# A change to a kernel

A Trainium2 kernel in raw Bass. Each change is traced through the code before it is run; then its result is given, and at the end why.

## The inputs

From the reference program:

~~~python
D_MODEL = 1024
BATCH = 1
SEQ = 256
DEPTH = 1
POOL_WINDOWS = (2, 4, 8, 16)
POOL_GROUPS = 4
POOL_GROUP_DIM = 128
POOL_WIDTH = POOL_GROUPS * POOL_GROUP_DIM
ATTN_HEADS = 8
ATTN_HEAD_DIM = 128
ATTN_WIDTH = ATTN_HEADS * ATTN_HEAD_DIM
KV_DIM = ATTN_HEAD_DIM
IDX_HEADS = 4
IDX_DIM = 64
TOPK_MAX = 256
Q_BLOCK = 128
N_BUCKETS = 32
MAX_DISTANCE = 128
N_MEM = 256
MEM_HEADS = 4
MEM_HEAD_DIM = 128
MEM_WIDTH = MEM_HEADS * MEM_HEAD_DIM
D_FF = -(-8 * D_MODEL // (3 * 256)) * 256
EPS = 1e-6
IN_SPLITS = (POOL_WIDTH, ATTN_WIDTH, KV_DIM, KV_DIM, IDX_HEADS * IDX_DIM, IDX_DIM, IDX_HEADS, D_MODEL, D_MODEL)
IN_WIDTH = sum(IN_SPLITS)
DEPTH_2 = 2
N_A_LAYERS = DEPTH_2 // 2
N_B_LAYERS = DEPTH_2 - N_A_LAYERS
DN_ALPHA = (2.0 * DEPTH_2) ** 0.25
DN_BETA = (8.0 * DEPTH_2) ** -0.25
LN_EPS = 1e-5
FFN_DIM = int(math.ceil(8 * D_MODEL / 3 / 256)) * 256
SGU_HIDDEN = 4 * D_MODEL
SGU_HALF = SGU_HIDDEN // 2
SGU_GROUPS = 8
SGU_GROUP_DIM = SGU_HALF // SGU_GROUPS
def setup_inputs(seed=0):
    out = dict(first_inputs(seed))
    for name, value in second_inputs(seed + 1).items():
        if name != "x":
            out[name + "_2"] = value
    return out
def setup_inputs(seed=0):
    import zlib
    import numpy as np
    out = dict(_drawn_inputs(seed))
    spreads = {}
    factors = {'norm_mix_post': 3.62,
     'pool_scale': 3.472,
     'norm_mem_pre': 4.209,
     'norm_mem_kv': 2.9,
     'norm_mem_post': 4.056,
     'norm_ffn_pre': 3.812,
     'norm_ffn_post': 16.072,
     'rel_table_2': 4.115,
     'sgu_ln_g_2': 8.0,
     'sgu_ln_b_2': 51.23,
     'sgu_b_s_2': 4.786,
     'cmp_b1_2': 24.293}
    for name, (base, spread) in spreads.items():
        noise = np.random.default_rng([zlib.crc32(name.encode()), seed]).standard_normal(out[name].shape)
        drawn = base * np.exp(spread * noise) if base else spread * noise
        out[name] = jnp.asarray(drawn.astype(out[name].dtype))
    for name, factor in factors.items():
        out[name] = (out[name] * factor).astype(out[name].dtype)
    return out
~~~

## The kernel

This version passes the check below. Parts that the changes do not touch are left out, as marked.

~~~python
from contextlib import ExitStack
import numpy as np
import concourse.bass as bass
from concourse import mybir
F32 = mybir.dt.float32
F32R = mybir.dt.float32r
I32 = mybir.dt.int32
ALU = mybir.AluOpType
ACT = mybir.ActivationFunctionType
AX_X = mybir.AxisListType.X
P = 128
D = 1024
S = 256
KD = D // P
# ... lines 15 to 22 left out
EPS1, EPS2 = 1e-6, 1e-5
ALPHA = 4.0 ** 0.25
UNIT = 2048
RING = 3
C_POOL, C_Q, C_K, C_QI, C_KI, C_GATE = 0, 512, 1536, 1792, 2048, 2116
V_PSCALE, V_B1, V_PE, V_BS, V_END = 0, 4, 8, 40, 48
K_ID, K_HOT, K_TRI, K_ICNT, K_BLK, K_CMASK, K_END = 0, 128, 640, 896, 960, 964, 996
# ... lines 30 to 44 left out
    for tb in range(2):
# ... lines 46 to 48 left out
def build(nc, A, out):
    ctx = ExitStack()
    with ctx:
        def sb(name, shape, dt=F32):
            return ctx.enter_context(nc.sbuf_tensor(name, shape, dt))
        def sem(name):
            return ctx.enter_context(nc.semaphore(name))
        raw = sb("raw", [P, RING, UNIT])
        minus_half = sb("minus_half", [P, 1])
        warm = sb("warm", [P, 16])
        whi = sb("whi", [P, RING, UNIT], F32R)
        wlo = sb("wlo", [P, RING, UNIT], F32R)
        st_hi = sb("st_hi", [P, 16, S], F32R)
        st_lo = sb("st_lo", [P, 16, S], F32R)
        hid_hi = sb("hid_hi", [P, 2, S], F32R)
        hid_lo = sb("hid_lo", [P, 2, S], F32R)
        silu = sb("silu", [P, 2, FC])
        hidden = sb("hidden", [P, 2, FC])
# ... lines 67 to 72 stand in the diff
        sumsq = sb("sumsq", [P, 24])
        first_half = sb("first_half", [P, 14])
        stats = sb("stats", [P, 2, 24])
        mv = sb("mv", [P, 2, 2])
        meansq = sb("meansq", [P, 48])
        rstd = sb("rstd", [P, 48])
        top8 = sb("top8", [P, 8])
        rowmax = sb("rowmax", [P, 6, 4])
        negmax = sb("negmax", [P, 3, 4])
        rowsum = sb("rowsum", [P, 6, 4])
# ... lines 83 to 87 left out
        ident = con[:, K_ID:K_ID + P]
# ... lines 89 to 162 left out
        ws_loaded = sem("ws_loaded")
        sgu_gb_loaded = sem("sgu_gb_loaded")
        cmp_w2_loaded = sem("cmp_w2_loaded")
# ... lines 166 to 172 stand in the diff
        wlo_ready = sem("wlo_ready")
        w_used = sem("w_used")
        bank_full = [sem(f"bank_full{b}") for b in range(8)]
        bank_read = [sem(f"bank_read{b}") for b in range(8)]
        hi_rounded = sem("hi_rounded")
        sumsq_ready = sem("sumsq_ready")
        var_ready = sem("var_ready")
        rstd_ready = sem("rstd_ready")
        xn_ready = sem("xn_ready")
        res_ready = sem("res_ready")
# ... lines 183 to 202 left out
        even_scored = sem("even_scored")
        prob_end_ready = sem("prob_end_ready")
        cmp_p_ready = sem("cmp_p_ready")
        act_step = sem("act_step")
# ... lines 207 to 212 stand in the diff
        def slot_view(s, kt):
            return raw[:, s, :].rearrange("p (k c) -> p k c", k=kt)
        def rows(w, k0, kt, c0, cols):
            return w[k0 * P:(k0 + kt) * P, c0:c0 + cols].rearrange("(k p) c -> p k c", p=P)
        def unit(w, k0, kt, c0, cols):
            s = len(unit_loads) % RING
            dst = raw[:, s, 0:kt * cols].rearrange("p (k c) -> p k c", k=kt)
# ... lines 220 to 293 left out
        split_no = {}
        splits = [0]
        def plan(key, bank, split=False, times=1, unit=None):
            use[key] = (bank, fills[bank])
            fills[bank] += times
            if unit is None:
                signal[key] = (bank_full[bank], signals[bank] + 1)
                signals[bank] += times
            else:
                signal[key] = (w_used, unit + 1)
            if split:
                plan_split(key, times)
        def plan_split(key, times=1):
# ... lines 307 to 320 left out
        def plan_ffn(n):
            plan(("up", n, 0), 4, times=FSTEPS)
            plan(("up", n, 1), 5, times=FSTEPS, unit=first["ffn", n] + 1)
            plan(("hid", n), 6, split=True, times=FSTEPS - 1)
            for tb in range(2):
                plan(("hid_last", n, tb), 6 + tb, split=True)
            for tb, h in ((0, 0), (0, 1), (1, 0)):
                plan(("y", ("ffn", n), tb, h), 2 * tb + h)
# ... lines 329 to 334 stand in the diff
        plan("widx", 5)
        plan("kv", 1, unit=first["kv"])
        for j, b in enumerate((2, 3, 4)):
# ... lines 338 to 422 left out
        def bank(key):
            return ps[:, use[key][0], :]
        def full(key, i=0):
            s, n = signal[key]
            return s, n + i
        def read(key, i=0):
            b, n = use[key]
            return bank_read[b], n + 1 + i
        def is_full(key):
            return bank_full[use[key][0]], 1
        def is_read(key):
            return bank_read[use[key][0]], 1
        NORM_ORDER = ["mix", "mem", ("ffn", 0), ("ffn", 1), "sgu", ("ffn", 2), ("ffn", 3), "nsa", ("ffn", 4)]
        RES = {name: 4 * i for i, name in enumerate(NORM_ORDER)}
        XN = {name: 4 * i for i, name in enumerate(["mix", "mem", "merged", "memq", "ffn0"])}
        GB0 = {name: 16 * (i + 1) for i, name in enumerate(NORM_ORDER)}
        GB1 = {name: 16 * (i + 1) for i, name in enumerate(["mem", "memq", "ffn0"] + NORM_ORDER[3:])}
        SQ_ORDER = [("mix", 0), ("mix", 1), ("mem", 0), ("mem", 1)]
# ... lines 441 to 444 left out
        VAR_ORDER = [(name, tb) for name in (("ffn", 1), "zv", "sgu", ("ffn", 2), ("ffn", 3), "nsa", ("ffn", 4))
                     for tb in range(2)]
        VAR = {key: i for i, key in enumerate(VAR_ORDER)}
        RS = {key: i for i, key in enumerate(SQ_ORDER + VAR_ORDER)}
        HALVED = {0: 1, 1: 2, first["ffn", 0] + 1: 3}
        BY_POOL = set()
        for name in ("sgv", ("ffn", 2), "v2", "k2", ("ffn", 4)):
            BY_POOL |= {first[name], first[name] + 1}
        def half_ready(name, tb, h):
            if name == "merged":
                return xn_ready, XN[name] + 2 * h + tb + 1
            if name in XN:
# ... lines 457 to 462 stand in the diff
        @block.sync
        def _(sp):
            def load_x(tb):
                sp.dma_start(res[:, tb, :], A["x"][0, tb * P:tb * P + P, :]).then_inc(x_loaded[tb], 16)
            def load_first(u):
                for h, (dst, src) in enumerate(unit_loads[u]):
                    sp.dma_start(dst, src).then_inc(first_loaded[2 * u + h], 16)
# ... lines 470 to 476 stand in the diff
            def slot_free(u):
                sp.wait_ge(wlo_ready, u - 2)
            def load_up(n, i, half, u, s):
                slot_free(u)
                dst = raw[:, s, :].rearrange("p (k g c) -> p k g c", k=4, g=2)
                for g in range(2):
                    w = SWIGLU[n][g][512 * half:512 * half + 512, bass.ds(FC * i, FC)]
                    sp.dma_start(dst[:, :, g, :], w.rearrange("(k p) c -> p k c", p=P)).then_inc(raw_loaded[s], 16)
            def load_down(n, i, u, s):
# ... lines 486 to 488 left out
                for h in range(2):
                    sp.dma_start(dst[:, h:h + 1, :], w[:, h:h + 1, :]).then_inc(raw_loaded[s], 16)
            def step(n, i, u0):
                for half in range(2):
                    u, s, _ = at(u0 + 2 + half, i - 1)
                    load_up(n, i, half, u, s)
                u, s, _ = at(u0 + 4, i - 1)
                load_down(n, i - 1, u, s)
            u = 2
            ffn = 0
            while u < UNITS:
                if unit_loads[u] is not None:
                    if u >= RING:
                        slot_free(u)
                    for dst, src in unit_loads[u]:
                        sp.dma_start(dst, src).then_inc(raw_loaded[u % RING], 16)
                    if u == 2:
                        sp.dma_start(con[:, K_ID + P:], A["shape_consts"][:, K_ID + P:]).then_inc(const_loaded, 16)
                        sp.dma_start(vec[:, :], A["vectors"]).then_inc(const_loaded, 16)
# ... lines 508 to 518 left out
            for tb in range(2):
                for h in range(2):
                    sp.wait_ge(*half_ready("out", tb, h))
                    sp.dma_start(out[0, tb * P:tb * P + P, 512 * h:512 * h + 512],
                                 res[:, tb, 512 * h:512 * h + 512]).then_inc(out_stored, 16)
            sp.wait_ge(out_stored, 64)
        @block.tensor
        def _(pe):
# ... lines 527 to 534 left out
            def weights(u, kt, cols):
                pe.wait_ge(wlo_ready, u + 1)
# ... lines 537 to 539 left out
            def features(u, tiles, k0=0, st=None):
                w = weights(u, KD, unit_len[u] // KD)
                for t, (c, o) in enumerate(tiles):
                    for k in range(KD):
                        if st is not None and t == 0 and k % 4 == 0:
                            wait_st(st, k // 4)
# ... lines 546 to 557 left out
            def turn_st(name, src, tb, q):
# ... lines 559 to 564 left out
                mm.then_inc(*is_full(key))
# ... lines 566 to 570 left out
            def wait_st(name, q):
                for tb in range(2):
                    pe.wait_ge(*read(("st", name, tb, q)))
            def by_block(parts, st=None, src=None, ahead=None, beside=None, each=None):
# ... lines 575 to 581 left out
                for tb in range(2):
# ... lines 583 to 586 left out
                    for u, kt, cols, k0, outs, keys, start, stop in parts:
# ... lines 588 to 593 left out
                        for k1 in range(0, kt, step):
# ... lines 595 to 598 left out
                            if halved and k1 == 0:
                                pe.wait_ge(half_hi_ready, HALVED[u])
                            else:
                                pe.wait_ge(whi_ready, u + 1)
                            if st is not None:
                                pe.wait_ge(hi_rounded, split_no["st", st, tb, q] + 1)
# ... lines 605 to 611 left out
                            if halved and k1 == 0:
                                pe.wait_ge(half_lo_ready, HALVED[u])
                            else:
                                pe.wait_ge(wlo_ready, u + 1)
# ... lines 616 to 621 left out
                            if st is not None:
                                pe.wait_ge(*read(("st", st, tb, q)))
# ... lines 624 to 628 left out
                        elif stop and keys[0] != keys[1]:
                            mm.then_inc(*is_full(keys[0]))
# ... lines 631 to 633 left out
            def chunked(u0, chunks, kt, keys, k0=0, c0=0, st=None, src=None, tail=False, waits=None, ahead=None,
# ... lines 635 to 639 left out
                while n < len(todo):
# ... lines 641 to 657 left out
                    if last:
                        mms[0].then_inc(*is_full(keys(c, 0)))
                    mms[1].then_inc(w_used, 1)
                    n += 1
            def keep_busy(n):
                x = kidx[:, 0, 0:P]
                for _ in range(n):
                    pe.matmul(bank("widx")[:, 0:P], x, x, start=True, stop=True)
# ... lines 666 to 671 stand in the diff
            pe.wait_ge(const_loaded, 32)
            pe.wait_ge(table_loaded, 32)
            pe.wait_ge(zeros_ready, 1)
            room("rows")
            pe.matmul(bank("rows"), table[:, :], con[:, K_HOT:K_HOT + 512], start=True,
                      stop=True).then_inc(*is_full("rows"))
# ... lines 678 to 688 left out
            mm.then_inc(*is_full("widx"))
# ... lines 690 to 697 left out
            mm.then_inc(*is_full(("dots", 0)))
            for j in range(2):
                room(("dots", 1 + j))
                pe.matmul(bank(("dots", 1 + j)), qidx[:, j, P:2 * P], kidx[:, :, :].rearrange("p a b -> p (a b)"),
                          start=True, stop=True).then_inc(*is_full(("dots", 1 + j)))
            def feature_pairs(name, n, k0=0, st=None, first_j=0):
                for j in range(first_j, n):
                    key = (name, j)
                    room(key)
                    features(first[name] + j, [(0, bank(key)[:, 0:S]), (P, bank(key)[:, S:2 * S])],
                             k0, st if j == 0 else None).then_inc(w_used, 1)
# ... lines 709 to 713 left out
            mm.then_inc(*is_full("vT"))
# ... lines 715 to 719 left out
            for j in range(2):
# ... lines 721 to 725 left out
                mm.then_inc(*is_full(("pool", j)))
# ... lines 727 to 729 left out
            def pool_rows(c, tb):
# ... lines 731 to 736 left out
                if tb == 0:
                    mm.then_inc(*is_full(key))
                else:
                    mm.then_inc(w_used, 1)
            def scores1(h):
# ... lines 742 to 747 left out
                pe.matmul(L[:, P:3 * P], q1[:, h, P:S], k1[:, :], start=True,
                          stop=True).then_inc(*is_full(("L1", h)))
            def turn1(h):
# ... lines 751 to 755 left out
                mm.then_inc(*is_full(("T1", h)))
            def values1(h):
# ... lines 758 to 762 left out
                pe.matmul(O[:, P:S], v1[:, 1, :], pT[:, S:S + P], start=False,
                          stop=True).then_inc(*is_full(("O1", h)))
# ... lines 765 to 842 left out
            def swiglu(n, name=None, src=None, ahead=None, beside=None, between=None):
# ... lines 844 to 847 left out
                def gate_up(i, base, j, between=None):
                    for half in range(2):
                        u, s, _ = at(base + half, j)
# ... lines 851 to 875 left out
                def down_weights(base, j):
                    u, s, _ = at(base, j)
# ... lines 878 to 946 left out
            def mix(j):
# ... lines 948 to 1111 left out
            def values2(i):
# ... lines 1113 to 1131 left out
                mm.then_inc(*is_full(key))
# ... lines 1133 to 1139 left out
            mm.then_inc(*is_full("vc"))
# ... lines 1141 to 1145 left out
            mm.then_inc(*is_full("g2T"))
# ... lines 1147 to 1188 left out
            out_rows(0, 6, 8).then_inc(*is_full(("y", "nsa", 0, 0)))
# ... lines 1190 to 1194 left out
        def _(act):
            nxt = [0]
            chain = [0]
            def link(ins):
                chain[0] += 1
                ins.then_inc(act_step, 1)
                act.wait_ge(act_step, chain[0])
            def split(u, s, q, n=UNIT):
# ... lines 1203 to 1205 left out
                act.copy(whi[:, s, 0:n], raw[:, s, 0:n]).then_inc(whi_ready, 1)
# ... lines 1207 to 1213 left out
            def split_first(u, h):
                act.wait_ge(first_loaded[2 * u + h], 16)
                x = slice(UNIT // 2 * h, UNIT // 2 * (h + 1))
                act.copy(whi[:, u, x], raw[:, u, x]).then_inc(whi_ready if h else half_hi_ready, 1)
            def split_half(u, h):
                _, s, q = at(u)
                if h == 0:
                    act.wait_ge(raw_loaded[s], 32 * q if s < 2 else 32 * (q + 1))
                    act.wait_ge(w_used, u - 2)
                x = slice(UNIT // 2 * h, UNIT // 2 * (h + 1))
                act.copy(whi[:, s, x], raw[:, s, x]).then_inc(whi_ready if h else half_hi_ready, 1)
                nxt[0] = u + h
            def st_out(name, tb, tiles=KD, k0=0):
                for q in range(tiles // 4):
                    key = ("st", name, tb, q)
# ... lines 1229 to 1234 stand in the diff
            warmed = [0]
            def warm_up(func):
                act.wait_ge(zeros_ready, 1)
                act.activation(warm[:, warmed[0]:warmed[0] + 1], minus_half[:, :], func)
# ... lines 1239 to 1253 stand in the diff
                for tb in blocks:
                    act.wait_ge(*full(("gate", c, tb)))
                    act.activation(gate[:, c // 2, tb, 512 * (c % 2):512 * (c % 2) + 512], bank(("gate", c, tb)),
# ... lines 1257 to 1261 left out
            act.copy(gb[:, 0, 0:512], bank("rows")).then_inc(*is_read("rows"))
            act.wait_ge(*read("rows"))
            act.dma_start(bias_rows[:, :], gb[:, 0, 0:512]).then_inc(rows_stored, 16)
# ... lines 1265 to 1270 left out
            act.copy(widxT[64:68, :], bank("kidx")[64:68, 0:S]).then_inc(*is_read("kidx"))
# ... lines 1272 to 1278 left out
            act.copy(v1T[:, :], bank("kv")[:, S:2 * S]).then_inc(*is_read("kv"))
# ... lines 1280 to 1293 left out
            for c in range(3):
# ... lines 1295 to 1297 left out
                if c == 1:
                    for j in range(2):
# ... lines 1300 to 1303 left out
                        mm.then_inc(hi_rounded, 1)
# ... lines 1305 to 1312 left out
            def turned1(h):
                act.wait_ge(*full(("T1", h)))
                act.copy(probT1[:, h % 2, :], bank(("T1", h))[:, 0:384]).then_inc(*is_read(("T1", h)))
            def heads_out1(h):
                act.wait_ge(*full(("O1", h)))
                act.copy(st_hi[:, h, :], bank(("O1", h))[:, 0:S]).then_inc(hi_rounded, 1)
# ... lines 1319 to 1584 left out
            def keys_copied():
                act.wait_ge(*full("kc"))
                act.copy(kc[:, :, :].rearrange("p a b -> p (a b)"), bank("kc")[:, 0:P]).then_inc(*is_read("kc"))
# ... lines 1588 to 1622 left out
            def turned2(i):
                for h in (2 * i, 2 * i + 1):
                    act.wait_ge(*full(("T2", h)))
                    act.copy(probT2[:, h % 2, :], bank(("T2", h))).then_inc(*is_read(("T2", h)))
            def heads_out(i):
                act.wait_ge(*full(("O2", i)))
                act.copy(st_hi[:, i, :], bank(("O2", i))[:, 0:S]).then_inc(hi_rounded, 1)
            beside(first["g2"])
            act.wait_ge(*full("g2"))
            act.copy(gateT2[0:48, :], bank("g2")[0:48, 0:S]).then_inc(*is_read("g2"))
# ... lines 1633 to 1659 left out
                    upto(first["o2"] + 1)
                if i + 2 == HEADS2 // 2:
                    upto(first["o2"] + 2)
            heads_out(HEADS2 // 2 - 1)
# ... lines 1664 to 1669 stand in the diff
            chain = [0]
            def link(ins):
                chain[0] += 1
                ins.then_inc(dve_step, 1)
                dve.wait_ge(dve_step, chain[0])
            def split(u, s, q, n=UNIT):
                dve.wait_ge(whi_ready, u + 1)
                if isinstance(u, int) and u - 1 in BY_POOL:
                    dve.wait_ge(wlo_ready, u)
                dve.tensor_tensor(wlo[:, s, 0:n], raw[:, s, 0:n], whi[:, s, 0:n].bitcast(F32),
                                  ALU.subtract).then_inc(wlo_ready, 1)
# ... lines 1681 to 1688 left out
            def st_out(name, tb, tiles=KD, k0=0, part=None):
                for q in range(tiles // 4):
                    if part not in (None, q):
                        continue
                    key = ("st", name, tb, q)
                    dve.wait_ge(hi_rounded, split_no[key] + 1)
                    hi, lo = (x[:, k0 + 4 * q:k0 + 4 * q + 4, tb * P:tb * P + P] for x in (st_hi, st_lo))
                    dve.tensor_tensor(lo, bank(key).rearrange("p (k t) -> p k t", k=4), hi.bitcast(F32),
                                      ALU.subtract).then_inc(*is_read(key))
            def root(name, tb):
                c = RS[name, tb]
                dve.wait_ge(rstd_ready, c + 1)
                return rstd[:, c:c + 1]
# ... lines 1702 to 1711 stand in the diff
                                             ALU.mult).then_inc(xn_ready, 1)
            def scale_rms(n, name, tb, h):
                dve.wait_ge(gb_loaded[0], GB0[n])
                key = ("y", n, tb, h)
                dve.wait_ge(sumsq_ready, SQ[name, tb] + h + 1)
                dve.tensor_tensor(tmp[:, tb, 512 * h:512 * h + 512], bank(key), gb[:, 0, 512 * h:512 * h + 512],
                                  ALU.mult).then_inc(*is_read(key))
            def add_rms(n, name, tb):
                y = root(name, tb)
                for (h, t), (_, r) in zip(halves(tmp, tb), halves(res, tb)):
                    dve.wait_ge(*read(("y", n, tb, h)))
                    dve.scalar_tensor_tensor(r, t, y, r, ALU.mult, ALU.add).then_inc(res_ready, 1)
# ... lines 1724 to 1727 left out
            def variance(name, tb, parts, eps):
                c = RS[name, tb]
                link(dve.bn_aggr(mv[:, tb, :], stats[:, tb, 0:6 * parts]))
                dve.tensor_scalar(meansq[:, c:c + 1], mv[:, tb, 1:2], eps, None, ALU.add).then_inc(var_ready, 1)
            def add_out(n, tb, h, halved):
# ... lines 1733 to 1735 left out
                dve.scalar_tensor_tensor(tmp[:, tb, 512 * h:512 * h + 512], res[:, tb, 512 * h:512 * h + 512], f * ALPHA,
                                         bank(key), ALU.mult, ALU.add).then_inc(*is_read(key))
            def stats_out(n, tb, h):
                dve.wait_ge(*read(("y", n, tb, h)))
                link(dve.bn_stats(stats[:, tb, 6 * h:6 * h + 6], tmp[:, tb, 512 * h:512 * h + 512]))
# ... lines 1741 to 1753 stand in the diff
                                             ALU.add).then_inc(res_ready, 1)
                centre(0)
                if between is not None:
                    between()
                    scale(0)
                    centre(1)
                else:
                    centre(1)
                    scale(0)
                scale(1)
            def post_norm_ln(n, name, halved, early=False):
                eps = EPS2 * (4.0 if halved else 1.0)
                if not early:
                    sum_out(n, 0, 0, halved)
                sum_out(n, 0, 1, halved)
                variance(n, 0, 2, eps)
                norm_out(n, 0)
                if name == "ln2":
                    add_out(n, 1, 0, halved)
                    st_out(name, 0, part=0)
                    stats_out(n, 1, 0)
                    st_out(name, 0, part=1)
                    sum_out(n, 1, 1, halved)
                elif not early:
                    sum_out(n, 1, 0, halved)
                    if name is not None:
                        st_out(name, 0, part=0)
                    sum_out(n, 1, 1, halved)
                else:
                    sum_out(n, 1, 1, halved)
                    st_out(name, 0, part=0)
                variance(n, 1, 2, eps)
                if name in (None, "ln2"):
                    norm_out(n, 1)
                else:
                    norm_out(n, 1, between=lambda: st_out(name, 0, part=1))
                if name is not None:
                    st_out(name, 1)
            def split_first(u, h):
                if h:
                    dve.wait_ge(whi_ready, u + 1)
                else:
                    dve.wait_ge(half_hi_ready, u + 1)
# ... lines 1797 to 1823 stand in the diff
            beside(first["qidx"])
            dve.wait_ge(*full("qidx"))
            dve.tensor_copy(qidx[:, :, :].rearrange("p a b -> p (a b)"), bank("qidx")).then_inc(*is_read("qidx"))
# ... lines 1827 to 1845 left out
            def top_round(r):
# ... lines 1847 to 1850 left out
                if r == TOPK // 4:
                    dve.tensor_scalar(selmask[:, :], score[:, :], TAKEN / 1.5, BIG_NEG, ALU.is_gt,
                                      ALU.mult).then_inc(selected, 1)
            def pool_out():
                for j in range(2):
                    key = ("pool", j)
                    dve.wait_ge(hi_rounded, split_no[key] + 1)
# ... lines 1858 to 1871 left out
            def pool_gate(c, tb):
# ... lines 1873 to 1875 left out
                dve.tensor_tensor(g, bank(("pp", c, tb)), g, ALU.mult).then_inc(*is_read(("pp", c, tb)))
# ... lines 1877 to 1890 left out
            def heads_low1(h):
                dve.wait_ge(hi_rounded, split_no["O1", h] + 1)
                dve.tensor_tensor(st_lo[:, h, :], bank(("O1", h))[:, 0:S], st_hi[:, h, :].bitcast(F32),
                                  ALU.subtract).then_inc(*is_read(("O1", h)))
# ... lines 1895 to 1919 left out
            def merge(c, tb):
# ... lines 1921 to 1924 left out
                dve.tensor_tensor(g, bank(("pa", c, tb)), g, ALU.mult).then_inc(*is_read(("pa", c, tb)))
                dve.wait_ge(*read(("pa", c, tb)))
                dve.wait_ge(*read(("pp", c, tb)))
                dve.tensor_tensor(tmp[:, tb, 512 * c:512 * c + 512], gate[:, 0, tb, 512 * c:512 * c + 512],
                                  g, ALU.add).then_inc(xn_ready, 1)
# ... lines 1930 to 1961 left out
            def max_m(h):
# ... lines 1963 to 1966 left out
                dve.tensor_scalar(negmax[:, b, 0:2], rowmax[:, b, 0:2], -1.0, None,
                                  ALU.mult).then_inc(max_ready, 1)
            def normalize_m(h):
# ... lines 1970 to 1973 left out
                dve.tensor_scalar(probm[:, b, S:512], probm[:, b, S:512], factor[:, b, 1:2], None,
                                  ALU.mult).then_inc(prob_ready, 1)
            def heads_low_m(h):
                dve.wait_ge(hi_rounded, split_no["Om", h] + 1)
                dve.tensor_tensor(st_lo[:, 8 + h, :], bank(("Om", h))[:, 0:S], st_hi[:, 8 + h, :].bitcast(F32),
                                  ALU.subtract).then_inc(*is_read(("Om", h)))
# ... lines 1980 to 1993 left out
            last = first["om"] + 1
            upto(last + 1)
            post_norm_rms("mem", "ymem", 0)
# ... lines 1997 to 2006 stand in the diff
                u0 = first["ffn", n]
                def hidden_in(i):
                    for tb in range(2):
                        dve.wait_ge(silu_ready, 2 * FSTEPS * n + tb + 1 + 2 * i)
                        dve.tensor_tensor(hidden[:, tb, :], bank(("up", n, tb))[:, FC:2 * FC], silu[:, tb, :],
                                          ALU.mult).then_inc(*is_read(("up", n, tb)))
                def hidden_last(tb):
                    key = ("hid_last", n, tb)
                    dve.wait_ge(hi_rounded, split_no[key] + 1)
                    hi, lo = (x[:, 8:10, tb * P:tb * P + P] for x in (st_hi, st_lo))
                    dve.tensor_tensor(lo, bank(key)[:, 0:2 * P].rearrange("p (f t) -> p f t", f=2), hi.bitcast(F32),
                                      ALU.subtract).then_inc(*is_read(key))
                def hidden_out(i):
                    dve.wait_ge(hi_rounded, split_no["hid", n] + 1 + i)
                    dve.tensor_tensor(hid_lo[:, :, :].rearrange("p a b -> p (a b)"), bank(("hid", n)),
                                      hid_hi[:, :, :].rearrange("p a b -> p (a b)").bitcast(F32),
                                      ALU.subtract).then_inc(*is_read(("hid", n)))
# ... lines 2024 to 2067 left out
            def um_mix(n):
# ... lines 2069 to 2072 left out
                dve.tensor_tensor(t.rearrange("p (a b) -> p a b", b=P), bank(key).rearrange("p (a b) -> p a b", b=P),
                                  view(bs_rows[:, j, 0:1], (0, 4), (1, P)), ALU.add).then_inc(*is_read(key))
# ... lines 2075 to 2077 left out
                dve.tensor_tensor(z, t, z, ALU.mult).then_inc(u_mixed, 1)
            def um_low(n):
# ... lines 2080 to 2082 left out
                dve.tensor_tensor(lo, zu[:, 2 * j:2 * j + 2, :], hi.bitcast(F32), ALU.subtract).then_inc(um_ready, 1)
# ... lines 2084 to 2182 left out
            def heads_out(i):
                key = ("O2", i)
                dve.wait_ge(hi_rounded, split_no[key] + 1)
                dve.tensor_tensor(st_lo[:, i, :], bank(key)[:, 0:S], st_hi[:, i, :].bitcast(F32),
                                  ALU.subtract).then_inc(*is_read(key))
            def cmp_in_exp(a):
# ... lines 2189 to 2203 left out
                dve.tensor_tensor(part, part, view(cmp_stat[:, 0, 16 * a:16 * a + 1], (1, 16), (0, 16)),
                                  ALU.subtract).then_inc(cmp_exp_in, 1)
# ... lines 2206 to 2228 left out
            def factors2(i):
                for h in (2 * i, 2 * i + 1):
# ... lines 2231 to 2236 left out
                    dve.tensor_tensor(fac, fac, gate2[:, :, 3 * h + 1:3 * h + 3], ALU.mult).then_inc(factor_ready, 1)
                    dve.wait_ge(factor_ready, h + 1)
                    seg = prob2[:, b, 2 * S:3 * S]
                    dve.tensor_scalar(seg, seg, factor[:, b, 3:4], None, ALU.mult).then_inc(prob_end_ready, 1)
# ... lines 2241 to 2276 left out
            beside(first["o2"] + 1)
            for tb in range(2):
                sum_out("nsa", tb, 0, False)
# ... lines 2280 to 2286 stand in the diff
            def link(ins):
                chain[0] += 1
                ins.then_inc(pool_step, 1)
                pool.wait_ge(pool_step, chain[0])
            def rms_root(name, tb):
                c = RS[name, tb]
                i = SQ[name, tb]
                if i < 4:
                    pool.wait_ge(sumsq_ready, i + 1)
                    link(pool.tensor_scalar(meansq[:, c:c + 1], sumsq[:, i:i + 1], 1.0 / D, EPS1, ALU.mult, ALU.add))
                else:
                    pool.wait_ge(sumsq_ready, i + 1)
                    link(pool.tensor_scalar(first_half[:, c:c + 1], sumsq[:, i:i + 1], 1.0, EPS1, ALU.mult, ALU.add))
                    pool.wait_ge(sumsq_ready, i + 2)
                    link(pool.tensor_scalar(meansq[:, c:c + 1], sumsq[:, i + 1:i + 2], 1.0, first_half[:, c:c + 1],
                                            ALU.mult, ALU.add))
                pool.tensor_tensor(rstd[:, c:c + 1], meansq[:, c:c + 1], minus_half[:, :],
                                   ALU.pow).then_inc(rstd_ready, 1)
            def var_root(name, tb):
                c = RS[name, tb]
                pool.wait_ge(var_ready, VAR[name, tb] + 1)
                pool.tensor_tensor(rstd[:, c:c + 1], meansq[:, c:c + 1], minus_half[:, :],
                                   ALU.pow).then_inc(rstd_ready, 1)
            def split(u):
                s = u % RING
                pool.wait_ge(whi_ready, u + 1)
                pool.wait_ge(wlo_ready, u)
                n = unit_len[u]
                pool.tensor_tensor(wlo[:, s, 0:n], raw[:, s, 0:n], whi[:, s, 0:n].bitcast(F32),
                                   ALU.subtract).then_inc(wlo_ready, 1)
            def norm_done(n):
                pool.wait_ge(res_ready, RES[n] + 4)
            def prenorm_done(name):
                pool.wait_ge(xn_ready, XN[name] + 4)
            def load_row(dst, row, signal):
                pool.dma_start(dst, bass.AP(row.tensor, row.offset, [[0, P], [1, row.shape[-1]]])).then_inc(signal, 16)
# ... lines 2323 to 2329 left out
            for tb in range(2):
                rms_root("mix", tb)
            pool.dma_start(poolw[:, :, :], A["pool_w"].rearrange("g c d -> c g d")).then_inc(poolw_loaded, 16)
            pool.wait_ge(rows_stored, 16)
# ... lines 2334 to 2340 stand in the diff
                pool.wait_ge(*read(("u", j)))
            link(pool.tensor_tensor(winA[:, :, 1:272], upad[:, :, 1:272], upad[:, :, 0:271], ALU.add))
            link(pool.tensor_tensor(winB[:, 1:4, 3:272], winA[:, 1:4, 3:272], winA[:, 1:4, 1:270], ALU.add))
            link(pool.tensor_tensor(winA[:, 2:4, 7:272], winB[:, 2:4, 7:272], winB[:, 2:4, 3:268], ALU.add))
            link(pool.tensor_tensor(winB[:, 3, 15:272], winA[:, 3, 15:272], winA[:, 3, 7:264], ALU.add))
            for g in range(4):
                win = (winA, winB)[g % 2]
                link(pool.tensor_tensor(win[:, g, 16:32], win[:, g, 16:32],
                                        con[:, K_ICNT + 16 * g:K_ICNT + 16 * g + 16], ALU.mult))
                link(pool.tensor_scalar(win[:, g, 32:272], win[:, g, 32:272], 1.0 / (2 << g), None, ALU.mult))
# ... lines 2351 to 2371 left out
            for tb in range(2):
                rms_root("mem", tb)
            prenorm_done("mem")
            load_row(gb[:, 1, :], A["norm_mem_pre"], gb_loaded[1])
            for tb in range(2):
                rms_root("ymix", tb)
                rms_root("memq", tb)
            norm_done("mix")
# ... lines 2380 to 2388 stand in the diff
            load_row(gb[:, 1, :], A["ln_b_2"][0, 0], gb_loaded[1])
            load_row(sgu_gb[:, 0, :], A["sgu_ln_g_2"][0], sgu_gb_loaded)
            load_row(sgu_gb[:, 1, :], A["sgu_ln_b_2"][0], sgu_gb_loaded)
# ... lines 2392 to 2395 left out
            def load_norm(i):
                load_row(gb[:, 0, :], A["ln_g_2"][i // 3, i % 3], gb_loaded[0])
# ... lines 2398 to 2444 left out
            for h in range(HEADS2):
# ... lines 2446 to 2449 left out
                for x in range(3):
                    seg = prob2[:, b, (0, P, S)[x]:(P, S, 2 * S)[x]]
                    mm = pool.tensor_scalar(seg, seg, factor[:, b, x:x + 1], None, ALU.mult)
# ... lines 2453 to 2460 stand in the diff
             "sgu_ln_b_2", "sgu_w_s_2", "sgu_w_out_2", "kv_w_2", "cmp_w1_2", "cmp_w2_2", "nsa_w_qg_2", "nsa_w_o_2"]
def _columns(v):
    return np.ascontiguousarray(np.asarray(v).reshape(-1, P).T)
# ... lines 2464 to 2480 left out
~~~

## The check

Each version is built for the chip and then run in the instruction-level simulator with its race detector on. The run must end, and the outputs must be finite and agree with the reference within bounds. A version can fail by a data race, a semaphore race, a deadlock, NaN or inf, wrong values, a read of memory that it has not written, or a refusal by the build. The simulator fills memory that was never written with NaN and refuses most reads of bytes that still belong to an earlier tile. The race detector takes semaphore waits and drains, with what follows from them, as order. Queue order serves between TensorE's matmuls and transposes, except in the row-tile case below; on another engine it does not order a compute instruction's write after an earlier compute instruction's read, whatever the distance. It also counts as data races, when nothing orders them, two engines on one PSUM bank and 32-partition quadrant, reads included; two matmuls from different row tiles of one tiling mode into one bank and quadrant; and two Pool instructions in which different Q7 cores both read or both write the same 16 partitions, the cores being counted from each operand's start partition. A wait on an engine's compute instruction covers its earlier compute instructions. Most reads of SBUF or PSUM bytes last written under another tensor's name are refused, padding included.

## Change 1, to the kernel above

~~~diff
--- before.py
+++ after.py
@@ -67,6 +67,8 @@
         res = sb("res", [P, 2, D])
         tmp = sb("tmp", [P, 2, D])
         gb = sb("gb", [P, 2, D])
+        scale_rows = sb("scale_rows", [KD, P])
+        scale_cols = sb("scale_cols", [P, KD])
         con = sb("con", [P, K_END])
         vec = sb("vec", [P, V_END])
         table = sb("table", [P, P])
@@ -166,7 +168,7 @@
         gb_loaded = [sem(f"gb{r}_loaded") for r in range(2)]
         raw_loaded = [sem(f"raw_loaded{s}") for s in range(RING)]
         first_loaded = [sem(f"first_loaded{q}") for q in range(4)]
-        gb_first_loaded = sem("gb_first_loaded")
+        scale_rows_loaded = sem("scale_rows_loaded")
         half_hi_ready = sem("half_hi_ready")
         half_lo_ready = sem("half_lo_ready")
         whi_ready = sem("whi_ready")
@@ -207,6 +209,9 @@
         dve_step = sem("dve_step")
         pool_step = sem("pool_step")
         out_stored = sem("out_stored")
+        out0_centred = sem("out0_centred")
+        out0_scaled = sem("out0_scaled")
+        out0_ready = sem("out0_ready")
         unit_loads = []
         unit_len = []
         first = {}
@@ -329,6 +334,7 @@
             plan(("y", ("ffn", n), 1, 1), 3, unit=first["ffn", n] + 3 * FSTEPS - 1)
         plan_st("mix")
         plan_chunks(lambda c, tb: ("gate", 0, tb), (2,), first["gate0"], 2)
+        plan("scale_cols", 0)
         plan("rows", 0)
         plan("kidx", 4, unit=first["kidx"])
         plan("qidx", 0, unit=first["qidx"])
@@ -457,6 +463,8 @@
                 return xn_ready, XN[name] + 2 * tb + h + 1
             n = {"b2": ("ffn", 0), "ln0": ("ffn", 1), "ln1": "sgu", "ln2": ("ffn", 2), "ln3": ("ffn", 3),
                  "ln4": "nsa", "out": ("ffn", 4)}[name]
+            if name == "out":
+                return (res_ready, RES[n] + h + 1) if tb else (out0_ready, h + 1)
             return res_ready, RES[n] + 2 * tb + h + 1
         ATT0 = {"self": 0, "mem": HEADS1, "nsa": HEADS1 + 4}
         block = ctx.enter_context(nc.Block())
@@ -470,7 +478,8 @@
             load_x(0)
             sp.dma_start(ident, A["shape_consts"][:, K_ID:K_ID + P]).then_inc(ident_loaded, 16)
             row = A["norm_mix_pre"]
-            sp.dma_start(gb[:, 1, :], bass.AP(row.tensor, row.offset, [[0, P], [1, D]])).then_inc(gb_first_loaded, 16)
+            sp.dma_start(scale_rows[:, :], bass.AP(row.tensor, row.offset, [[P, KD], [1, P]]))\
+                .then_inc(scale_rows_loaded, 16)
             load_first(0)
             load_x(1)
             load_first(1)
@@ -666,6 +675,9 @@
             pe.wait_ge(zeros_ready, 1)
             keep_busy(24)
             pe.wait_ge(ident_loaded, 16)
+            pe.wait_ge(scale_rows_loaded, 16)
+            pe.transpose(bank("scale_cols")[:, 0:KD], scale_rows[:, :],
+                         ident[0:KD, 0:KD]).then_inc(*is_full("scale_cols"))
             transpose_st("mix", tmp, 0)
             keep_busy(6)
             chunked(first["gate0"], 1, KD, lambda c, tb: ("gate", 0, tb), st="mix", src=tmp)
@@ -1229,6 +1241,13 @@
                     act.wait_ge(*full(key))
                     act.copy(st_hi[:, k0 + 4 * q:k0 + 4 * q + 4, tb * P:tb * P + P],
                              bank(key).rearrange("p (k t) -> p k t", k=4)).then_inc(hi_rounded, 1)
+            def scaled_out(tb, q):
+                key = ("st", "mix", tb, q)
+                act.wait_ge(*full(key))
+                for k in range(4):
+                    mm = act.mul(st_hi[:, 4 * q + k, tb * P:tb * P + P], bank(key)[:, k * P:k * P + P],
+                                 scale_cols[:, 4 * q + k:4 * q + k + 1])
+                mm.then_inc(hi_rounded, 1)
             def square(name, src, tb, junk):
                 c = SQ[name, tb]
                 act.activation(junk, src, ACT.Square, accum_out=sumsq[:, c:c + 1]).then_inc(sumsq_ready, 1)
@@ -1239,15 +1258,20 @@
                 warmed[0] += 1
             act.wait_ge(x_loaded[0], 16)
             square("mix", res[:, 0, :], 0, tmp[:, 0, :])
+            act.wait_ge(*full("scale_cols"))
+            act.copy(scale_cols[:, :], bank("scale_cols")[:, 0:KD]).then_inc(*is_read("scale_cols"))
+            act.wait_ge(*read("scale_cols"))
+            scaled_out(0, 0)
             split_first(0, 0)
-            st_out("mix", 0)
+            scaled_out(0, 1)
             split_first(0, 1)
             act.wait_ge(x_loaded[1], 16)
             square("mix", res[:, 1, :], 1, tmp[:, 1, :])
             split_first(1, 0)
             split_first(1, 1)
             nxt[0] = 2
-            st_out("mix", 1)
+            scaled_out(1, 0)
+            scaled_out(1, 1)
             warm_up(ACT.Sigmoid)
             upto(2)
             def gate_out(c, blocks=(0, 1)):
@@ -1664,6 +1688,12 @@
             for k in range(4):
                 beside(first["o2"] + k)
             swiglu(4, "ln4")
+            c = RS[("ffn", 4), 0]
+            act.wait_ge(out0_centred, 1)
+            act.wait_ge(rstd_ready, c + 1)
+            for h in range(2):
+                t = tmp[:, 0, 512 * h:512 * h + 512]
+                act.mul(t, t, rstd[:, c:c + 1]).then_inc(out0_scaled, 1)
         @block.vector
         def _(dve):
             nxt = [0]
@@ -1702,10 +1732,7 @@
             def halves(x, tb):
                 return [(h, x[:, tb, 512 * h:512 * h + 512]) for h in range(2)]
             def pre_norm(name, src, dst, tb):
-                if name == "mix":
-                    dve.wait_ge(gb_first_loaded, 16)
-                else:
-                    dve.wait_ge(gb_loaded[1], GB1[name])
+                dve.wait_ge(gb_loaded[1], GB1[name])
                 y = root(name, tb)
                 for (h, a), (_, o) in zip(halves(src, tb), halves(dst, tb)):
                     dve.scalar_tensor_tensor(o, a, y, gb[:, 1, 512 * h:512 * h + 512], ALU.mult,
@@ -1741,13 +1768,15 @@
             def sum_out(n, tb, h, halved):
                 add_out(n, tb, h, halved)
                 stats_out(n, tb, h)
+            def centre_out(tb, h):
+                t = tmp[:, tb, 512 * h:512 * h + 512]
+                return dve.scalar_tensor_tensor(t, t, mv[:, tb, 0:1], gb[:, 0, 512 * h:512 * h + 512],
+                                                ALU.subtract, ALU.mult)
             def norm_out(n, tb, between=None):
                 for r in range(2):
                     dve.wait_ge(gb_loaded[r], (GB0, GB1)[r][n])
                 def centre(h):
-                    t = tmp[:, tb, 512 * h:512 * h + 512]
-                    link(dve.scalar_tensor_tensor(t, t, mv[:, tb, 0:1], gb[:, 0, 512 * h:512 * h + 512],
-                                                  ALU.subtract, ALU.mult))
+                    link(centre_out(tb, h))
                 def scale(h):
                     t, r = (x[:, tb, 512 * h:512 * h + 512] for x in (tmp, res))
                     dve.scalar_tensor_tensor(r, t, root(n, tb), gb[:, 1, 512 * h:512 * h + 512], ALU.mult,
@@ -1797,27 +1826,41 @@
                 x = slice(UNIT // 2 * h, UNIT // 2 * (h + 1))
                 dve.tensor_tensor(wlo[:, u, x], raw[:, u, x], whi[:, u, x].bitcast(F32),
                                   ALU.subtract).then_inc(wlo_ready if h else half_lo_ready, 1)
-            def split_half(u, h):
+            def split_half(u):
                 s = u % RING
-                if h:
-                    dve.wait_ge(whi_ready, u + 1)
-                else:
-                    dve.wait_ge(half_hi_ready, HALVED[u])
-                x = slice(UNIT // 2 * h, UNIT // 2 * (h + 1))
+                dve.wait_ge(whi_ready, u + 1)
+                dve.wait_ge(half_lo_ready, HALVED[u])
+                x = slice(UNIT // 2, UNIT)
                 dve.tensor_tensor(wlo[:, s, x], raw[:, s, x], whi[:, s, x].bitcast(F32),
-                                  ALU.subtract).then_inc(wlo_ready if h else half_lo_ready, 1)
-                nxt[0] = u + h
+                                  ALU.subtract).then_inc(wlo_ready, 1)
+                nxt[0] = u + 1
+            def divide(tb):
+                y = root("mix", tb)
+                for (h, a), (_, o) in zip(halves(res, tb), halves(tmp, tb)):
+                    dve.tensor_scalar(o, a, y, None, ALU.mult).then_inc(xn_ready, 1)
+            def scaled_low(tb, q):
+                key = ("st", "mix", tb, q)
+                dve.wait_ge(hi_rounded, split_no[key] + 1)
+                t = slice(tb * P, tb * P + P)
+                for k in range(4):
+                    c = 4 * q + k
+                    mm = dve.scalar_tensor_tensor(st_lo[:, c, t], bank(key)[:, k * P:k * P + P], scale_cols[:, c:c + 1],
+                                                  st_hi[:, c, t].bitcast(F32), ALU.mult, ALU.subtract)
+                mm.then_inc(*is_read(key))
             dve.wait_ge(x_loaded[0], 16)
-            pre_norm("mix", res, tmp, 0)
+            divide(0)
+            dve.wait_ge(*read("scale_cols"))
+            scaled_low(0, 0)
             split_first(0, 0)
-            st_out("mix", 0)
+            scaled_low(0, 1)
             split_first(0, 1)
             split_first(1, 0)
             dve.wait_ge(x_loaded[1], 16)
-            pre_norm("mix", res, tmp, 1)
+            divide(1)
             split_first(1, 1)
             nxt[0] = 2
-            st_out("mix", 1)
+            scaled_low(1, 0)
+            scaled_low(1, 1)
             upto(2)
             dve.wait_ge(const_loaded, 32)
             beside(first["kidx"])
@@ -1997,10 +2040,9 @@
             pre_norm("ffn0", res, tmp, 0)
             scale_rms("mem", "ymem", 1, 0)
             st_out("ffn0", 0)
-            split_half(last + 2, 0)
             scale_rms("mem", "ymem", 1, 1)
             add_rms("mem", "ymem", 1)
-            split_half(last + 2, 1)
+            split_half(last + 2)
             pre_norm("ffn0", res, tmp, 1)
             st_out("ffn0", 1)
             def swiglu(n):
@@ -2280,7 +2322,17 @@
             upto(first["ffn", 4])
             post_norm_ln("nsa", "ln4", False, early=True)
             swiglu(4)
-            post_norm_ln(("ffn", 4), None, True)
+            last = ("ffn", 4)
+            for h in range(2):
+                sum_out(last, 0, h, True)
+            variance(last, 0, 2, 4.0 * EPS2)
+            dve.wait_ge(gb_loaded[0], GB0[last])
+            centre_out(0, 0)
+            centre_out(0, 1).then_inc(out0_centred, 1)
+            for h in range(2):
+                sum_out(last, 1, h, True)
+            variance(last, 1, 2, 4.0 * EPS2)
+            norm_out(last, 1)
         @block.gpsimd
         def _(pool):
             chain = [0]
@@ -2334,7 +2386,6 @@
             pool.dma_start(shifted1[:, :, :], bass.AP(bias_rows, 0, [[1, P], [512, HEADS1], [1, S]]))\
                 .then_inc(bias1_loaded, 16)
             load_row(gb[:, 0, :], A["norm_mix_post"], gb_loaded[0])
-            prenorm_done("mix")
             load_row(gb[:, 1, :], A["norm_mem_kv"], gb_loaded[1])
             pool.wait_ge(const_loaded, 32)
             for j in range(2):
@@ -2380,9 +2431,15 @@
             load_row(gb[:, 0, :], A["norm_mem_post"], gb_loaded[0])
             prenorm_done("memq")
             load_row(gb[:, 1, :], A["norm_ffn_pre"], gb_loaded[1])
-            for tb in range(2):
-                rms_root("ymem", tb)
-                rms_root("ffn0", tb)
+            rms_root("ymem", 0)
+            rms_root("ffn0", 0)
+            rms_root("ymem", 1)
+            u = first["ffn", 0] + 1
+            x = slice(0, UNIT // 2)
+            pool.wait_ge(half_hi_ready, HALVED[u])
+            pool.tensor_tensor(wlo[:, u % RING, x], raw[:, u % RING, x], whi[:, u % RING, x].bitcast(F32),
+                               ALU.subtract).then_inc(half_lo_ready, 1)
+            rms_root("ffn0", 1)
             norm_done("mem")
             load_row(gb[:, 0, :], A["norm_ffn_post"], gb_loaded[0])
             prenorm_done("ffn0")
@@ -2453,8 +2510,13 @@
                 mm.then_inc(prob_ready, 1)
             layer_norm("nsa", first["ffn", 4])
             load_norm(5)
-            for tb in range(2):
-                var_root(("ffn", 4), tb)
+            var_root(("ffn", 4), 0)
+            pool.wait_ge(gb_loaded[1], GB1["ffn", 4])
+            for h in range(2):
+                pool.wait_ge(out0_scaled, h + 1)
+                x = slice(512 * h, 512 * h + 512)
+                pool.tensor_tensor(res[:, 0, x], tmp[:, 0, x], gb[:, 1, x], ALU.add).then_inc(out0_ready, 1)
+            var_root(("ffn", 4), 1)
 _MATRICES = ["x", "mem", "norm_mix_pre", "norm_mem_kv", "norm_mem_pre", "norm_ffn_pre", "norm_mix_post", "w_in", "pool_w", "w_proj_pool", "w_proj_attn", "rel_bias_table",
              "w_out", "norm_mem_post", "w_q_mem", "w_kv_mem", "w_o_mem", "norm_ffn_post", "w_gate_up", "w_down",
              "rel_table_2", "ln_g_2", "ln_b_2", "ffn_w1_2", "ffn_w3_2", "ffn_w2_2", "sgu_w_in_2", "sgu_ln_g_2",
~~~

### Trace

1. Hunks in order.
   - New SBUF `scale_rows` [8,128] and `scale_cols` [128,8].
   - `gb_first_loaded` becomes `scale_rows_loaded`. New semaphores `out0_centred`, `out0_scaled`, `out0_ready`.
   - `plan("scale_cols", 0)` is placed before `plan("rows", 0)`.
   - `half_ready("out")` is split by `tb`.
   - SP loads `norm_mix_pre` as 8 rows. PE transposes it into bank 0.
   - ACT gains `scaled_out`, a copy to `scale_cols`, and two tail muls.
   - DVE: `divide` and `scaled_low` replace `pre_norm`/`st_out` for mix. `centre_out` is factored out. `split_half` does only half 1. The last norm is unrolled.
   - Pool: `prenorm_done("mix")` is removed, the first half of unit F+1 (F = `first["ffn",0]`) is split here, and the final add into `res[:,0]` is added.

2. Scale layout. The source pattern `[[P, KD],[1, P]]` puts element 128k+p at `scale_rows[k,p]`. The transpose with `ident[0:8,0:8]` has contraction 8 and gives [128,8], so `scale_cols[p,k]` is the scale of feature 128k+p. Tile q=1,k=3 uses column 7, features 896..1023. This agrees with `4*q+k` in `st_hi`. All 8 rows are written by the DMA, and PE waits `scale_rows_loaded` 16 and `ident_loaded` 16 first.

3. Does bank 0 count correctly? The transpose is issued before the mix transposes but planned after them. If mix or gate0 used bank 0, its fill number would be wrong. Gate0 is planned from bank 2. The banks of `plan_st` stand in left-out lines. Printed facts: `rows` on bank 0 was planned right after them. If bank 0 is fresh, `scale_cols` is full 1/read 1 and `rows` becomes full 2/read 2, both derived by `plan`. `room("rows")` precedes the next write. Nothing printed contradicts this; the plan lines for st are unseen.

4. ACT start. It squares block 0, waits full, copies 8 columns, and waits its own `read("scale_cols")` before `act.mul` takes a column as scale. The Trainium skill's VectorE page reports that on ScalarE too a value just produced is read stale as the next op's scale without a wait; that wait is here. DVE also executes `dve.wait_ge(*read("scale_cols"))`. An ACT scale may be a [128,1] operand, and input PSUM and output SBUF are legal.

5. Split arithmetic. hi = round(t·s) in F32R. lo is `(bank * scale_cols) - st_hi` with ops mult, subtract: one PSUM tensor and one SBUF tensor, all at partition 0. `hi_rounded` rises once per (tb,q) in the order (0,0),(0,1),(1,0),(1,1), as `split_no` was planned. The increment sits on the fourth mul and covers the first three, so DVE does not enter the bank while ACT reads. The `is_read` on the fourth DVE op likewise covers the earlier three. `divide` gives `xn_ready` 1,2 then 3,4, as XN["mix"]=0 expects. The ACT junk in `tmp[:,tb]` is overwritten only after `root`, which follows `sumsq_ready`.

6. Can the start deadlock? PE needs only DMAs and `zeros_ready` for the scale transpose. ACT `scaled_out(0,0)` needs PE, which needs DVE `divide(0)`, which needs the Pool root and ACT's first square. DVE `scaled_low(0,0)` needs that ACT mul, then `split_first(0,0)` needs `half_hi_ready` 1, issued next by ACT. `scaled_out(0,1)` precedes `scaled_low(0,1)`. In block 1 too, each `scaled_out` precedes its `scaled_low`. No cycle.

7. Removed `prenorm_done("mix")`. It protected `gb[:,1]` from overwrite while mix was read. The only mix reader of `gb[:,1]` and SP's write there are both gone. The load for mem gives `gb_loaded[1]` 16, GB1["mem"]. Later loads still sit behind `prenorm_done("mem")`, value 8. Nothing else printed hung on that wait; `gb[:,0]` is guarded by `rows_stored`.

8. Pool half split, u=F+1. Pool waits `half_hi_ready` 3. ACT raised it after `w_used >= u-2`, so the previous user of the slot, unit u-3, has been read by PE and `wlo` is free; raw was loaded before ACT's copy. It writes columns 0..1023 and DVE writes 1024..2047. DVE waits `half_lo_ready` 3 before its `wlo_ready` increment, so SP's `slot_free` for the slot's next raw load also follows Pool's raw read.

9. Is the `half_lo_ready` increment by another engine a semaphore race? Increments 1 and 2 are DVE's, awaited by PE for units 0 and 1. ACT's third `half_hi_ready` follows `w_used` past those units, so Pool's increment comes after them and their waits. Ordered.

10. Could Pool's new wait block roots? Order is ymem0, ffn0 0, ymem1, split, ffn0 1: the RS order is kept. The old DVE needed `half_hi_ready` 3 before `scale_rms("mem","ymem",1,1)` and `add_rms` block 1, so it cannot depend on ffn0 root 1. DVE now waits for Pool after `add_rms`, whose ymem1 root is before the split. No cycle.

11. Final block 0. `sum_out` waits its PSUM read and links `bn_stats`; `variance` links `bn_aggr`, so `mv[:,0]` and `tmp` are complete before `centre_out`. GB0 for gb row 0 is awaited. The two centres touch distinct halves; `out0_centred` on the second covers the first. The following DVE work writes `tmp[:,1]`, `stats[:,1]`, `mv[:,1]`: disjoint from ACT's block.

12. ACT waits `out0_centred` 1 and `rstd_ready` c+1, where root order equals RS order. It multiplies in place, raising `out0_scaled` to 1, 2. Pool waits each, waits `gb_loaded[1]` at GB1 = 16·9 = 144, and adds into `res[:,0]`. `add_out`'s reads of `res[:,0]` precede the centre on DVE and are covered by the chain through ACT. Formula ((t-m)·g)·r+b is unchanged, with eps 4·EPS2 as before.

13. Is Pool's wait before `var_root(("ffn",4),1)` circular? It needs ACT's muls, which need centre 0 and root 0, both earlier. DVE's last `norm_out(1)` waits root 1 only after that. PE has no new wait. Closed.

14. Output counts. RES[("ffn",4)] = 32. Block 0 no longer raises `res_ready`; block 1 raises 33 and 34, and `half_ready` returns 32+h+1. `out0_ready` is 1, 2. SP stores exactly the awaited halves; `out_stored` still reaches 64.

15. Space grows 512+32 bytes per partition; the full total cannot be formed from what is printed. Three semaphores are net new. All new Pool operands are SBUF from partition 0, so each Q7 core keeps its own partitions.

16. Forecast. No fault followed. The riskiest new access is Pool's write of `wlo` in slot u % RING, closed by `pool.wait_ge(half_hi_ready, HALVED[u])` through ACT's `w_used` wait, and by DVE's `half_lo_ready` wait for the reload. Residual risk is the unseen bank choice of `plan_st` for bank 0. The version should pass.

Verdict before the run: it passes the check (chance of passing: 86 in 100).

### Result

The version passed the check. It also gave the right result on a Trainium2 chip.

## Why change 1 passed

A near version failed with a data race:

~~~text
RaceCondition: Single-core race (core 0)
WRITE(raw) without proper synchronization with prior op READ(raw) which is Pool instruction #84, but this WRITE is only synchronized with Pool instructions through #83. The current op is SDMA packets on HWDGE queue of SP (qSPDynamicHW) engines 0,1,2,3,4,5,6,7,8,9,10,11,12,13,14,15 (#84 on engine 0).
Prior Instruction I-9400 :  PL TensorTensor wait:S[half_hi_ready]>=3 out=[dt.float32r@wlo_set:[[6144, 128], [1, 1024]]] in=[dt.float32@raw_set:[[6144, 128], [1, 1024]], dt.float32@whi_set:[[6144, 128], [1, 1024]]] op=AluOpType.subtract  update:S[half_lo_ready]++1
[cut]
~~~

From that version to this one:

~~~diff
--- before.py
+++ after.py
@@ -1827,14 +1827,12 @@
                 dve.tensor_tensor(wlo[:, u, x], raw[:, u, x], whi[:, u, x].bitcast(F32),
                                   ALU.subtract).then_inc(wlo_ready if h else half_lo_ready, 1)
-            def split_half(u, h):
+            def split_half(u):
                 s = u % RING
-                if h:
-                    dve.wait_ge(whi_ready, u + 1)
-                else:
-                    dve.wait_ge(half_hi_ready, HALVED[u])
-                x = slice(UNIT // 2 * h, UNIT // 2 * (h + 1))
+                dve.wait_ge(whi_ready, u + 1)
+                dve.wait_ge(half_lo_ready, HALVED[u])
+                x = slice(UNIT // 2, UNIT)
                 dve.tensor_tensor(wlo[:, s, x], raw[:, s, x], whi[:, s, x].bitcast(F32),
-                                  ALU.subtract).then_inc(wlo_ready if h else half_lo_ready, 1)
-                nxt[0] = u + h
+                                  ALU.subtract).then_inc(wlo_ready, 1)
+                nxt[0] = u + 1
             def divide(tb):
                 y = root("mix", tb)
@@ -2045,5 +2043,5 @@
             scale_rms("mem", "ymem", 1, 1)
             add_rms("mem", "ymem", 1)
-            split_half(last + 2, 1)
+            split_half(last + 2)
             pre_norm("ffn0", res, tmp, 1)
             st_out("ffn0", 1)
~~~

The easiest place to break is the reload of the `raw` slot of unit u = `first["ffn", 0] + 1`. Pool now reads columns 0 to 1023 of that slot and raises only `half_lo_ready`. SP's `slot_free` waits only on `wlo_ready`: for the slot's next unit, u+3, it asks for u+1, the value DVE's second-half subtract brings.

What keeps it right is `dve.wait_ge(half_lo_ready, HALVED[u])`, with value 3, ahead of that subtract. The order then runs from Pool's read through its increment, DVE's wait and `wlo_ready` to SP's DMA. Before the change DVE did both halves, so its later increment covered its earlier read.

The near version's DVE second half waited only on `whi_ready`. Its message names the pair: a write of `raw` on qSPDynamicHW against the read by Pool instruction #84, I-9400, which waits for `half_hi_ready` 3 and raises `half_lo_ready`. The write was ordered with Pool only through #83. PE's own wait on `half_lo_ready` guards its use of `wlo`; nothing on SP's path to the reload took it in.

The deciding rule is the check's: semaphore waits and drains, with what follows from them, give order, and a wait on an engine's compute instruction covers that engine's earlier compute instructions, but not another engine's that nothing had ordered before it. Whether the near version gives wrong values on a chip is not run.

The trace in hindsight. The forecast was right. Step 8 decided it: DVE waits for `half_lo_ready` 3 before its `wlo_ready` increment, so the reload follows Pool's read. Step 16 named Pool's write of `wlo` as the riskiest access but gave the same wait for the reload, which is the hazard the near run shows.

Step 4 is overstated: "a value just produced is read stale as the next op's scale" on ScalarE. The VectorE page measured that for an accumulator output used as the next op's `scale`, not for a copied column.

Step 3 rested on the left-out `plan_st` lines; the pass settles the doubt over the counts of bank 0 in the check. The root order in steps 10 and 12 rested partly on left-out lines of `SQ_ORDER`; the pass shows no failure there.

To carry over. When half of an engine's work moves to another engine, check each wait that used the old engine's later increment to cover both halves, the reload of the source buffer included: that increment must now follow a wait on the new engine's, or the waiting engine must itself be ordered after the new engine's increment.
